# A change to a kernel

A Trainium2 kernel in raw Bass. Each change is traced through the code before it is run; then its result is given, and at the end why.

## The inputs

From the reference program:

~~~python
D_MODEL = 1024
BATCH = 1
SEQ = 256
DEPTH = 1
DEC_BATCH = 8
DEC_SEQ = 1
PAST_LEN = 1024
PAGE_SIZE = 128
N_HEADS = 16
N_KV_HEADS = 2
HEAD_DIM = 64
GROUP = N_HEADS // N_KV_HEADS
WINDOW = 128
ATTN_W = N_HEADS * HEAD_DIM
KV_W = N_KV_HEADS * HEAD_DIM
D_RNN = 1280
N_RNN_BLOCKS = 10
RNN_BLOCK = D_RNN // N_RNN_BLOCKS
CONV_W = 4
LRU_C = 8.0
N_EXPERTS = 32
TOP_K = 4
D_FF = 1024
SWIGLU_LIMIT = 7.0
SWIGLU_ALPHA = 1.702
MOE_BLOCK = 128
LN_EPS = 1e-5
DEEPNORM_ALPHA = (2 * DEPTH) ** 0.25
DEEPNORM_BETA = (8 * DEPTH) ** -0.25
PROJ_SPLITS = [ATTN_W, KV_W, KV_W, D_RNN, D_RNN, D_MODEL, D_MODEL]
PROJ_W = sum(PROJ_SPLITS)
kernel_name = "hybrid_swa_rglru_moe_deepnorm_step"
~~~

## The kernel

This version passes the check below. Parts that the changes do not touch are left out, as marked.

~~~python
from collections import namedtuple
from contextlib import ExitStack
import numpy as np
import concourse.bass as bass
from concourse import mybir
F32 = mybir.dt.float32
F32R = mybir.dt.float32r
I32 = mybir.dt.int32
ALU = mybir.AluOpType
ACT = mybir.ActivationFunctionType
AX = mybir.AxisListType
P = 128
D = 1024
SEQ, DECB = 256, 8
T = SEQ + DECB
KD = D // P
TILES = [(0, 128), (128, 128), (256, 8)]
NH, NKV, HD = 16, 2, 64
# ... lines 19 to 21 left out
DR = 1280
RT = DR // P
CONV = 4
NE, TOPK, DFF = 32, 4, 1024
FT = 2 * DFF // P
LIMIT, SALPHA = 7.0, 1.702
ALPHA = 2.0 ** 0.25
EPS = 1e-5
PROJ = D + 2 * KVW + 2 * DR + 2 * D
CAP = 64
# ... lines 32 to 35 left out
NSTAT = 30
# ... lines 37 to 42 left out
SLOT = 2048
UPP = 4
PER = 6
NP = 10
XS = 64
LAST_PARTS = ((0, 2), (2, 3), (3, 4))
FIRST = ((0, 2), (2, 4), (4, 8))
C_ID, C_TRI = 0, 128
# ... lines 51 to 91 left out
    chunks, tiles = [], []
# ... lines 93 to 110 left out
    for n, (name, idx, _, _) in enumerate(tiles):
# ... lines 112 to 124 left out
def build(nc, a):
    chunks, tiles, order, NPC = plan()
# ... lines 127 to 133 left out
    with ExitStack() as whole:
        def sb(name, shape, dt=F32, scope=whole):
            return scope.enter_context(nc.sbuf_tensor(name, shape, dt))
        def sem(name):
            return whole.enter_context(nc.semaphore(name))
        pair = [whole.enter_context(nc.psum_tensor(f"pair{i}", [P, 2, 512], F32)) for i in range(4)]
        bank = [pair[i // 2][:, i % 2, :] for i in range(8)]
        GLU, LIN, GATH, TURN, ACTT, DOWN, SPOS, SGATE = bank
        const = sb("const", [P, C_KEEP])
        ident = const[:, C_ID:C_ID + P]
# ... lines 144 to 149 left out
        bx = sb("bx", [P, D])
# ... lines 151 to 162 left out
        sums = sb("sums", [P, 4])
# ... lines 164 to 227 left out
        xg = sb("xg", [P, 4, 2, CAP], scope=late)
        at = sb("at", [P, 4, 2, CAP], scope=late)
# ... lines 230 to 234 left out
        bsel = sb("bsel", [P, CAP], scope=late)
        gsb = sb("gsb", [P, 512], scope=late)
        sig = sb("sig", [P, 512], scope=late)
        lsb = sb("lsb", [P, 512], scope=late)
# ... lines 239 to 329 left out
        table_done = sem("table_done")
        table_ready = sem("table_ready")
        kv_stored = sem("kv_stored")
        bup_loaded = sem("bup_loaded")
        ln2_loaded = sem("ln2_loaded")
        half_used = sem("half_used")
        first_refill = sem("first_refill")
        last_part = [sem(f"last_part{i}") for i in range(len(LAST_PARTS))]
# ... lines 338 to 343 stand in the diff
        matched = sem("matched")
        bsel_ready = sem("bsel_ready")
        gathered = sem("gathered")
        gx_ready = sem("gx_ready")
        gx_turned = sem("gx_turned")
        xg_ready = sem("xg_ready")
        gt_ready = sem("gt_ready")
        presummed = sem("presummed")
        glu_done = sem("glu_done")
        glu_taken = sem("glu_taken")
        sig_ready = sem("sig_ready")
        gs_ready = sem("gs_ready")
        lin_taken = sem("lin_taken")
        act_ready = sem("act_ready")
        act_turned = sem("act_turned")
        at_ready = sem("at_ready")
        y_ready = sem("y_ready")
        combined = sem("combined")
        added = sem("added")
# ... lines 363 to 385 left out
        Blk = namedtuple("Blk", "first k last")
        LOOP_PAIR = NSTAT * PER
        def after(blk):
            return Blk(blk.first + 1, blk.k, False)
        def count(blk, per, extra):
            value = blk.first * per + extra
            return value if blk.k is None else blk.k * per + value
        def place(blk, i):
            if blk.last:
                q = LOOP_PAIR + PER + i
                rounds = blk.k + q // NP if q >= LOOP_PAIR + NP else q // NP + 1
            else:
                q = blk.first * PER + i
                rounds = q // NP + 1 if blk.k is None else blk.k + (q // NP + 1)
            return ring[q % NP], ring_loaded[q % NP], rounds * 16
# ... lines 401 to 404 left out
        EARLY = 5
        CH_ATT, CH_RNN = 24, 28
        X1_TO = ((4, 0), (5, 0), (4, 0), (5, 0), (1, 256))
        ORDER = (2, 0, 1)
        QUARTER = D // 4
        QUARTER_TO = (6, 2, 7, 1)
        RAW_TO = (0, 2, 0, 2)
# ... lines 412 to 418 stand in the diff
        def _(sp):
            wao = flat("w_attn_out").rearrange("(k p) n -> p k n", p=P)
            wro = flat("w_rnn_out").rearrange("(k p) n -> p k n", p=P)
            w_up = a["w_up"].rearrange("l e d n -> (l e d) n")
            w_down = a["w_down"].rearrange("l e d n -> (l e d) n")
            def used(c):
                if c < NPC:
# ... lines 426 to 432 left out
                else:
                    sp.wait_ge(x1_ready, 4)
            def expert_pair(blk, i, row0):
                dst, landed, _ = place(blk, i)
                if i < UPP:
                    src, k = w_up[bass.ds(row0 + i * 2 * P, 2 * P), :], 2
                else:
# ... lines 440 to 445 stand in the diff
                        w_down[bass.ds(row0 + (i - UPP) * 4 * P, 4 * P), :].rearrange("(p k) n -> p k n", p=P))
            for c, (kind, at0) in enumerate(chunks):
                if c >= RING:
                    used(c - RING)
                if kind == "win":
                    n0 = 0
                    if c == 0:
                        for i, ((k0, k1), done) in enumerate(zip(FIRST, first_part)):
                            sp.dma_start(slot(c)[:, k0 * 256:k1 * 256], a[f"w_first{i}"]).then_inc(done, 16)
# ... lines 455 to 468 left out
                for dst, src in pieces:
                    sp.dma_start(dst, src).then_inc(loaded[c % RING], 16)
                if c == 2:
                    sp.dma_start(ident, a["consts"][:, C_ID:C_ID + P]).then_inc(s_ident, 16)
# ... lines 473 to 476 left out
                if c == RING:
# ... lines 478 to 480 left out
                    sp.dma_start(bx[XS:XS + DECB, :], a["x_sample"][:, 0, :]).then_inc(s_x[2], 16)
                if c == RING + 1:
# ... lines 483 to 486 left out
                    for g in range(2):
                        sp.dma_start(bx[g * NE:(g + 1) * NE, :], flat("b_up")[:, g * DFF:(g + 1) * DFF]).then_inc(bup_loaded, 16)
                if c == CH_ATT:
# ... lines 490 to 493 left out
                    expert_pair(Blk(0, None, False), 0, 0)
                if CH_RNN <= c < CH_RNN + EARLY - 1:
                    sp.wait_ge(y_rnn_ready, 1)
                    sp.wait_ge(pack_ready, 1)
                    expert_pair(Blk(0, None, False), c - CH_RNN + 1, 0)
            sp.wait_ge(merged_ready, 8)
            sp.wait_ge(pack_stored, 16)
            for b in range(NSTAT):
                for i in range(PER):
                    q = b * PER + i
                    if q < EARLY:
                        continue
                    if q > NP:
                        sp.wait_ge(used_up, q - NP + 1)
# ... lines 508 to 511 left out
                    if q == 3 * PER:
# ... lines 513 to 516 left out
                    if q == NP:
                        dst, src = refill_parts(Blk(b, None, False), i, b * D)
                        sp.wait_ge(half_used, 1)
                        sp.dma_start(dst[:, 0:2, :], src[:, 0:2, :]).then_inc(first_refill, 16)
                        sp.wait_ge(used_up, 1)
                        sp.dma_start(dst[:, 2:4, :], src[:, 2:4, :]).then_inc(place(Blk(b, None, False), i)[1], 16)
                        continue
                    expert_pair(Blk(b, None, False), i, b * D)
# ... lines 525 to 527 left out
            with sp.Fori(0, n) as k:
                e = sp.value_load(tablei[0:1, bass.ds(column + k, 1)], min_val=0, max_val=NE - 1)
                row0 = e * D
                for i in range(PER):
                    sp.wait_ge(used_up, k * PER + ((NSTAT - 1) * PER + i + 1))
                    expert_pair(Blk(NSTAT, k, False), i, row0)
            for i in range(PER):
                q = LOOP_PAIR + PER + i
                if q < LOOP_PAIR + NP:
# ... lines 537 to 548 stand in the diff
            for q in range(4):
                c = slice(q * QUARTER, (q + 1) * QUARTER)
                for i, name in enumerate(("ln2_g", "ln2_b")):
                    sp.dma_start(ln2[32 * q:32 * q + 32, 2 * D + i * QUARTER:2 * D + (i + 1) * QUARTER],
                                 a[name][:, c].partition_broadcast(32)).then_inc(ln2_loaded, 16)
            for t in range(2):
                sp.wait_ge(fin_ready, t + 1)
                sp.dma_start(a["o_yp"][0, t * P:(t + 1) * P, :], tokens(t)).then_inc(y_out, 16)
            sp.wait_ge(fin_ready, 3)
            sp.dma_start(a["o_ys"], lsb[:, 0:QUARTER]).then_inc(y_out, 16)
            sp.wait_ge(y_out, 48)
        @block.gpsimd
        def _(pool):
# ... lines 562 to 577 left out
        def _(act):
            for i, (k0, k1) in enumerate(FIRST):
                act.dma_start(xT[:, k0:k1, :], a[f"xT{i}"]).then_inc(s_xT[i], 16)
            act.wait_ge(warm_ready, 1)
            act.activation(warm[:, :], warm[:, :], ACT.Copy)
            def turned_x(g, frm, col, ready, value, done):
                act.wait_ge(ready, value)
                if g < 4:
                    t, d0 = g // 2, 4 * (g % 2)
                    act.activation(xT[:, d0:d0 + 4, t * P:(t + 1) * P],
                                   bank[frm][:, :].rearrange("p (d n) -> p d n", d=4), ACT.Copy).then_inc(done, 1)
                else:
                    act.activation(xT[:, :, SEQ:T], bank[frm][:, col:col + 64].rearrange("p (d n) -> p d n", d=KD),
                                   ACT.Copy).then_inc(done, 1)
            def exps(n):
                act.wait_ge(max_ready, n + 2)
                for par_ in range(2):
                    h = 2 * n + par_
                    for blk, c in ((0, slice(0, 128)), (1, slice(128, 384))):
# ... lines 597 to 600 left out
            for what, n in order:
                if what == "tile":
                    name, idx, _, _ = tiles[n]
                    ps = bank[n % 4][:, 0:T]
                    act.wait_ge(tile_done, n + 1)
                    if name == "kv":
                        ins = act.activation((kT if idx == 0 else vT)[:, :], ps, ACT.Copy)
                    elif name == "q":
                        ins = act.activation(qT[:, idx, :], ps, ACT.Copy, scale=HD ** -0.5)
                    elif name == "xr":
                        act.activation(xrp[:, idx, 3:3 + SEQ], ps[:, 0:SEQ], ACT.Copy)
                        ins = act.activation(xrs[:, idx, :], ps[:, SEQ:T], ACT.Copy)
                    elif name in ("r", "i"):
# ... lines 614 to 616 left out
                        ins = act.activation((rg if name == "r" else ig)[:, idx, :], ps, ACT.Identity,
                                             bias=par[:, col:col + 1])
                    else:
                        ins = act.activation({"yr": yr, "ga": ga, "gb": gb}[name][:, idx, :], ps, ACT.Copy)
                    ins.then_inc(tile_evac, 1)
                elif what == "kvturn":
                    act.wait_ge(lam_in, 1)
                    act.activation(lamt[:, 2, :], lamt[:, 1, :], ACT.Exp, scale=-1.0).then_inc(lam_exp, 1)
# ... lines 625 to 627 left out
                    act.activation(v8[:, :], bank[7][0:DECB, 0:P], ACT.Copy).then_inc(kv_ready, 1)
# ... lines 629 to 645 left out
                elif what == "gate" and n == 0:
                    act.wait_ge(tile_evac, N_GATES)
                    act.activation(rg[:, :, :], rg[:, :, :], ACT.Sigmoid).then_inc(gates_done, 1)
# ... lines 649 to 653 left out
                    act.activation(ig[:, :, :], ig[:, :, :], ACT.Sigmoid).then_inc(gates_done, 1)
# ... lines 655 to 660 left out
                elif what == "gate":
                    act.wait_ge(ratio_ready, 1)
                    act.activation(sg[:, :, :], sg[:, :, :], ACT.Sqrt, scale=2.0).then_inc(root_done, 1)
# ... lines 664 to 667 left out
                elif what == "sample":
# ... lines 669 to 672 left out
                    elif n == 3:
                        act.wait_ge(s_pv, 1)
                        act.activation(o8, bank[5][:, 0:256].rearrange("p (i k) -> p i k", i=2), ACT.Copy).then_inc(s_oc, 1)
            act.wait_ge(tile_evac, NT1)
            act.activation(ga[:, :, :], ga[:, :, :], ACT.Sigmoid).then_inc(gates_done, 1)
            act.activation(gb[:, :, :], gb[:, :, :], ACT.Sigmoid).then_inc(gates_done, 1)
            def root(t, ready, value, done):
                r = rows_of(t)
                act.wait_ge(ready, value)
                act.activation(sd[r, t:t + 1], mv[r, t, 1:2], ACT.Sqrt, bias=epsc[r, :]).then_inc(done, 1)
# ... lines 683 to 690 left out
            for q in range(4):
                act.activation(small[:, q * QUARTER:(q + 1) * QUARTER], bank[1][32 * q:32 * q + DECB, 0:QUARTER], ACT.Copy)\
# ... lines 693 to 698 left out
            for q in range(4):
                act.wait_ge(raw_turned, q + 1)
                act.activation(xT[:, 2 * q:2 * q + 2, P:SEQ], bank[RAW_TO[q]][:, 0:256].rearrange("p (d n) -> p d n", d=2),
                               ACT.Copy).then_inc(raw_copied, 1)
# ... lines 703 to 705 left out
            def take_gather(blk):
                act.wait_ge(gathered, count(blk, 1, 1))
                act.activation(gx[:, :], GATH[:, :], ACT.Copy).then_inc(gx_ready, 1)
            def take_turned(blk):
                act.wait_ge(gx_turned, count(blk, 1, 1))
                act.activation(xg[:, :, :, :].rearrange("p j h n -> p (j h n)"), TURN[:, :], ACT.Copy)\
                    .then_inc(xg_ready, 1)
            def take_y(blk):
                act.wait_ge(used_up, count(blk, PER, PER))
                act.activation(ysb[:, :], DOWN[:, :], ACT.Copy).then_inc(y_ready, 1)
            def sigmoid(blk):
                act.wait_ge(glu_taken, count(blk, 1, 1))
                act.activation(sig[:, :], gsb[:, :], ACT.Sigmoid, scale=SALPHA).then_inc(sig_ready, 1)
            def take_act(blk):
                act.wait_ge(act_turned, count(blk, 1, 1))
                act.activation(at[:, :, :, :].rearrange("p j h n -> p (j h n)"), ACTT[:, :], ACT.Copy)\
                    .then_inc(at_ready, 1)
            def run(blk):
                sigmoid(blk)
                take_act(blk)
# ... lines 726 to 728 left out
            take_gather(Blk(0, None, False))
            turned_x1(2, 4)
            take_turned(Blk(0, None, False))
            turned_x1(3, 5)
            act.activation(warm[:, :], warm[:, :], ACT.Sigmoid)
            for b in range(NSTAT):
                run(Blk(b, None, False))
            act.wait_ge(table_ready, 1)
            n = loop_count(act)
# ... lines 738 to 746 stand in the diff
                                      bias=0.0 if bias is None else bias, accum_out=to)
            x1 = pair[FINAL[1]][:, :, :].rearrange("p a n -> p (a n)")
            act.wait_ge(final_done, 2)
            moved_sum(x1, tokens(1), negm2[:, 0:1], -1.0 / D, None).then_inc(own_sum, 1)
            root(0, var2_ready, 1, sd2_ready)
            act.wait_ge(own_sum, 1)
            moved_sum(x1, tokens(1), sums[:, 1:2], 1.0, negm2[:, 0:1]).then_inc(own_sum, 1)
            act.wait_ge(final_done, 3)
            moved_sum(QUARTERS, gsb[:, 0:QUARTER], sums[:, 2:3], -1.0 / D, None).then_inc(part_summed, 1)
            act.wait_ge(own_sum, 2)
            act.activation(sd[:, 1:2], sums[:, 1:2], ACT.Sqrt, scale=1.0 / D, bias=epsc[:, :]).then_inc(sd2_ready, 1)
            act.wait_ge(all_summed, 1)
            act.activation(negm2[:, 1:2], LIN[:, 0:1], ACT.Copy).then_inc(own_sum, 1)
            act.wait_ge(own_sum, 3)
            act.wait_ge(part_summed, 1)
            moved_sum(QUARTERS, gsb[:, 0:QUARTER], sums[:, 3:4], 1.0, negm2[:, 1:2]).then_inc(part_summed, 1)
            act.wait_ge(all_summed, 2)
            act.activation(sd[:, 2:3], LIN[:, 8:9], ACT.Sqrt, scale=1.0 / D, bias=epsc[:, :]).then_inc(sd2_ready, 1)
        @block.tensor
        def _(pe):
            def stay_busy(n):
                for _ in range(n):
                    pe.matmul(bank[7][:, 0:P], ones[:, :], ones[:, :], start=True, stop=True)
            def turn_x(g, to, col, done):
                if g < 4:
                    t, d0 = g // 2, 4 * (g % 2)
                    for j in range(4):
                        last = pe.transpose(bank[to][:, j * P:(j + 1) * P], xtok[:, t, (d0 + j) * P:(d0 + j + 1) * P],
                                            ident)
                else:
                    r = rows_of(2)
                    for d in range(KD):
                        last = pe.transpose(bank[to][:, col + d * 8:col + d * 8 + 8], bx[r, d * P:(d + 1) * P], ident[r, r])
                last.then_inc(done, 1)
            pe.wait_ge(ones_ready, 1)
            stay_busy(8)
            def scores(n):
# ... lines 784 to 787 left out
                for q0, c0, width in ((0, 0, 128), (P, 128, 256)):
                    for par_ in range(2):
                        r = slice(par_ * 64, par_ * 64 + 64)
# ... lines 791 to 793 left out
            def weigh(n):
# ... lines 795 to 797 left out
                for to, blk, part, first, last in ((6, 0, 0, True, True), (7, 0, 1, True, False), (7, 1, 2, False, True)):
                    for par_ in range(2):
                        ins = pe.matmul(bank[to][par_ * 64:par_ * 64 + 64, 384:512], vtok[:, blk, g * HD:(g + 1) * HD],
                                        pT[:, par_, part * P:(part + 1) * P], start=first, stop=last)
                ins.then_inc(pv_done, 1)
# ... lines 803 to 821 left out
            for what, n in order:
# ... lines 823 to 841 left out
                elif what == "kvturn":
# ... lines 843 to 846 left out
                    pe.transpose(bank[7][0:DECB, 0:P], vT[:, SEQ:T], ident).then_inc(kv_turned, 1)
# ... lines 848 to 886 left out
            for m in range(16):
# ... lines 888 to 891 left out
                if m < 8:
                    c, half = CH_AO + m // 2, m % 2
                    w, src, kk = slot(c).rearrange("p (k n) -> p k n", k=KD), oT, KD
                else:
                    c, half = CH_RO + m - 8, 0
                    w, src, kk = slot(c)[:, 0:DR].rearrange("p (k n) -> p k n", k=RT), yr, RT
# ... lines 898 to 1018 left out
            def gather_tile(t, first, last):
                for h in range(2):
                    ins = pe.matmul(GATH[h * CAP:(h + 1) * CAP, :], onehot[:, t, :], xtok[:, t, h * 512:(h + 1) * 512],
                                    start=first, stop=last)
                return ins
            def gather(blk):
                pe.wait_ge(onehot_ready, count(blk, 1, 1))
                gather_tile(0, True, False)
                gather_tile(1, False, False)
            def row_group(g, to, first, last):
                r = slice(32 * g, 32 * g + 32)
                for h in range(2):
                    ins = pe.matmul(to[h * CAP:(h + 1) * CAP, :], bsel[r, :], bx[r, h * 512:(h + 1) * 512],
                                    start=first, stop=last)
                return ins
            def biases_and_samples():
                row_group(0, GLU, True, False)
                row_group(1, LIN, True, False)
                row_group(2, GATH, False, True).then_inc(gathered, 1)
            def routes():
                r = slice(96, 128)
                for c, to in ((0, SPOS), (512, SGATE)):
                    for h in range(2):
                        last = pe.matmul(to[h * CAP:(h + 1) * CAP, 0:T], bsel[r, :], bx[r, c:c + T], start=True, stop=True)
# ... lines 1043 to 1046 left out
            def turn_gathered(blk):
                pe.wait_ge(gx_ready, count(blk, 1, 1))
                for j in range(4):
                    first = (j // 2) * 2 * P + j % 2
                    last = pe.transpose(TURN[:, j * P:(j + 1) * P], gx[:, first:first + 2 * P - 1:2], ident)
                last.then_inc(gx_turned, 1)
            def landed(blk, i):
                _, s, value = place(blk, i)
                pe.wait_ge(s, value)
            def up_rows(blk, i, row, to, first_col):
                w, _, _ = place(blk, i)
                for h in range(2):
                    c = row * 2 * DFF + first_col + h * 512
                    last = pe.matmul(to[h * CAP:(h + 1) * CAP, :], xg[:, 2 * (i % 2) + row, i // 2, :], w[:, c:c + 512],
                                     start=False, stop=i == UPP - 1 and row == 1)
                return last
            def up(blk, i):
                landed(blk, i)
                for row in range(2):
                    up_rows(blk, i, row, GLU, 0)
                    last = up_rows(blk, i, row, LIN, DFF)
                    if blk.first == 0 and i == 0 and row == 0:
                        last.then_inc(half_used, 1)
                last.then_inc(used_up, 1)
            def up_end(blk):
                landed(blk, 2)
                up_rows(blk, 2, 0, GLU, 0)
                up_rows(blk, 2, 1, GLU, 0)
                up_rows(blk, 2, 0, LIN, DFF)
                landed(blk, 3)
                up_rows(blk, 3, 0, GLU, 0)
                up_rows(blk, 3, 1, GLU, 0).then_inc(glu_done, 1)
                up_rows(blk, 2, 1, LIN, DFF).then_inc(used_up, 1)
                up_rows(blk, 3, 0, LIN, DFF)
                up_rows(blk, 3, 1, LIN, DFF).then_inc(used_up, 1)
            def turn_act(blk):
                pe.wait_ge(act_ready, count(blk, 1, 1))
                for j in range(4):
                    last = pe.transpose(ACTT[:, j * P:(j + 1) * P], lsb[:, j:4 * P:4], ident)
# ... lines 1086 to 1099 stand in the diff
                                         start=i == UPP and kk == 0, stop=i == PER - 1 and kk == 3)
                last.then_inc(used_up, 1)
            def combine(blk, with_biases=False):
                pe.wait_ge(y_ready, count(blk, 1, 0))
                pe.wait_ge(gt_ready, count(blk, 1, 0))
                pe.wait_ge(gnew_ready, count(blk, 1, 1))
                if with_biases:
                    pe.wait_ge(biases_loaded, 32)
                def biases(j):
                    for h in range(2):
                        r = slice(h * NE, (h + 1) * NE)
# ... lines 1111 to 1115 left out
                for j in range(4):
                    if j == 3:
                        pe.wait_ge(added, count(blk, 4, -3))
                        if with_biases:
                            biases(3)
                    for h in range(2):
                        last = pe.matmul(pair[ADD_PAIR[j]][:, h, 0:T], ysb[h * CAP:(h + 1) * CAP, j * P:(j + 1) * P],
                                         gt[h * CAP:(h + 1) * CAP, :], start=not with_biases, stop=True)
                    last.then_inc(combined, 1)
            def run(blk, step=None, stepped=None):
                pe.wait_ge(xg_ready, count(blk, 1, 1))
                up(blk, 0)
# ... lines 1128 to 1131 left out
                up(blk, 1)
# ... lines 1133 to 1138 left out
                up_end(blk)
                if blk.first > 0:
                    pe.wait_ge(added, count(blk, 4, 0))
                gather(after(blk))
                pe.wait_ge(bsel_ready, count(blk, 1, 2))
                pe.wait_ge(lin_taken, count(blk, 1, 1))
                turn_act(blk)
# ... lines 1146 to 1149 left out
                pe.wait_ge(at_ready, count(blk, 1, 1))
                down(blk, UPP)
                turn_gathered(after(blk))
                down(blk, UPP + 1)
            begin = Blk(0, None, False)
# ... lines 1155 to 1161 left out
            row_group(0, GLU, True, False)
            row_group(1, LIN, True, False)
# ... lines 1164 to 1170 left out
            run(Blk(1, None, False), count_tokens, over_ready)
            run(Blk(2, None, False), place_extra, extra_ready)
            run(Blk(3, None, False), extra_table, table_ready)
            for b in range(4, NSTAT):
                run(Blk(b, None, False))
            n = loop_count(pe)
            with pe.Fori(0, n) as k:
                run(Blk(NSTAT, k, False))
            def presum(t):
                t0, _ = TILES[t]
                for h in range(2):
                    for j in range(4):
                        pe.matmul(pair[FINAL[t]][:, h, j * P:(j + 1) * P], yT[:, j, h, t0:t0 + P], ident,
                                  start=j == 0, stop=False)
            def presum_quarters():
                for k in range(2):
                    for q in range(4):
                        pe.matmul(QUARTERS[32 * q:32 * q + 32, k * P:(k + 1) * P], xT[:, 2 * q + k, T - 32:T], ident,
                                  start=k == 0, stop=False)
            def last_block(t):
                t0, _ = TILES[t]
                for h in range(2):
                    last = pe.matmul(pair[FINAL[t]][:, h, :], gt[h * CAP:(h + 1) * CAP, t0:t0 + P],
                                     ysb[h * CAP:(h + 1) * CAP, :], start=False, stop=True)
                last.then_inc(final_done, 1)
            def last_quarters():
                for q in (0, 2, 1, 3):
                    r, c = slice(q // 2 * CAP, q // 2 * CAP + CAP), q % 2 * QUARTER
                    last = pe.matmul(QUARTERS[32 * q:32 * q + 32, :], gt[r, T - 32:T], ysb[r, c:c + QUARTER],
# ... lines 1200 to 1219 stand in the diff
            last_block(1)
            last_quarters()
            pe.wait_ge(across_ready, 1)
            for i in range(2):
                pe.wait_ge(part_summed, i + 1)
                pe.matmul(LIN[:, 8 * i:8 * i + 1], across, sums[:, 2 + i:3 + i], start=True, stop=True)\
                    .then_inc(all_summed, 1)
        @block.vector
        def _(dve):
            steps = [0]
            def link(ins):
                steps[0] += 1
                ins.then_inc(v, 1)
# ... lines 1233 to 1235 left out
            dve.memset(bx[XS:XS + 32, :], 0.0).then_inc(x_cleared, 1)
# ... lines 1237 to 1268 left out
            SEGS = ((0, slice(0, 128)), (1, slice(128, 384)))
            def maxima(n):
# ... lines 1271 to 1280 left out
                h = slice(2 * n, 2 * n + 2)
# ... lines 1282 to 1294 left out
            def conv(n):
# ... lines 1296 to 1302 left out
                for j in range(1, CONV):
                    dve.scalar_tensor_tensor(out=o, in0=xrp[:, n, j:j + SEQ], scalar=w(j), in1=o,
                                             op0=ALU.mult, op1=ALU.add)
                    src = stat[:, n, j:24:3] if j < 3 else xrs[:, n, :]
                    ins = dve.scalar_tensor_tensor(out=os_, in0=src, scalar=w(j), in1=os_, op0=ALU.mult, op1=ALU.add)
                    if j < CONV - 1:
                        link(ins)
                    else:
                        ins.then_inc(conv_ready, 1)
            def recurrence():
                dve.wait_ge(s_bd, 32)
                for i, (to, by) in enumerate(((wc, gain_f), (wb, offset_f))):
                    link(dve.tensor_tensor(to, wr[:, :, :], by.unsqueeze(2).broadcast_to([P, KD, NE]), ALU.mult))
                    ins = dve.tensor_reduce(wsum[:, i * NE:(i + 1) * NE], to.rearrange("p k e -> p e k"), AX.X, ALU.add)
                ins.then_inc(wsum_ready, 1)
# ... lines 1318 to 1336 left out
            for what, n in order:
# ... lines 1338 to 1343 left out
                elif what == "sample" and n == 0:
# ... lines 1345 to 1348 left out
                    for g in range(2):
                        for q in range(2):
                            src = qT[q * 64:q * 64 + 64, 4 * g:4 * g + 4, SEQ:T].rearrange("p f b -> p b f")
# ... lines 1352 to 1370 left out
                elif what == "sample" and n == 4:
                    dve.wait_ge(s_ot, 1)
                    ps = bank[4][:, 0:256].rearrange("p (b h) -> p b h", b=DECB)
                    for g in range(2):
                        for q in range(2):
                            dst = oT[q * 64:q * 64 + 64, 4 * g:4 * g + 4, SEQ:T].rearrange("p f b -> p b f")
# ... lines 1377 to 1405 left out
            def normalise(t, value, parts):
# ... lines 1407 to 1411 left out
                for part in range(parts):
                    c = slice(part * w, (part + 1) * w)
                    ins = dve.scalar_tensor_tensor(out=x[:, c], in0=x[:, c], scalar=mv[r, t, 0:1], in1=gains[r, c],
# ... lines 1415 to 1491 left out
            def select_rows(column):
                dve.tensor_scalar(bsel[:, :], key, posc[:, bass.ds(column, 1)], None, ALU.is_equal).then_inc(bsel_ready, 1)
# ... lines 1494 to 1523 left out
            softmax(rows_of(2), slice(2, 3), 3).then_inc(gates_ready, 1)
            softmax(slice(0, P), slice(0, 2), 3).then_inc(gates_ready, 1)
# ... lines 1526 to 1528 left out
            def next_rows(blk, column):
                dve.wait_ge(gathered, count(blk, 1, 1))
                one_hot(column)
                dve.wait_ge(spread, count(blk, 1, 1))
                select_rows(column)
            def take_routes(blk, column):
                dve.wait_ge(spread, count(blk, 1, 1))
                dve.wait_ge(gt_ready, count(blk, 1, 0))
                dve.tensor_scalar(gnew[:, :], SPOS[:, 0:T], slotc[:, bass.ds(column, 1)], None,
                                  ALU.is_equal).then_inc(matched, 1)
                dve.wait_ge(matched, count(blk, 1, 1))
                dve.tensor_tensor(gnew[:, :], gnew[:, :], SGATE[:, 0:T], ALU.mult).then_inc(gnew_ready, 1)
            def adds(blk):
                for j in range(4):
                    dve.wait_ge(combined, count(blk, 4, j - 3))
                    y, more = yT[:, j, :, :], pair[ADD_PAIR[j]][:, :, 0:T]
                    if blk.first == 1:
                        ins = dve.scalar_tensor_tensor(out=y, in0=y, scalar=ALPHA, in1=more, op0=ALU.mult, op1=ALU.add)
                    else:
                        ins = dve.tensor_tensor(y, y, more, ALU.add)
                    ins.then_inc(added, 1)
            def copy_gates(blk):
                dve.wait_ge(gnew_ready, count(blk, 1, 1))
                dve.tensor_copy(gt[:, :], gnew[:, :]).then_inc(gt_ready, 1)
            def activate(blk):
                dve.wait_ge(glu_done, count(blk, 1, 1))
                dve.tensor_scalar(gsb[:, :], GLU[:, :], LIMIT, None, ALU.min).then_inc(glu_taken, 1)
                dve.wait_ge(sig_ready, count(blk, 1, 1))
                dve.wait_ge(glu_taken, count(blk, 1, 1))
                dve.tensor_tensor(gsb[:, :], gsb[:, :], sig[:, :], ALU.mult).then_inc(gs_ready, 1)
                dve.wait_ge(used_up, count(blk, PER, UPP))
                dve.tensor_scalar(lsb[:, :], LIN[:, :], LIMIT, -LIMIT, ALU.min, ALU.max).then_inc(lin_taken, 1)
                dve.wait_ge(lin_taken, count(blk, 1, 1))
                dve.wait_ge(gs_ready, count(blk, 1, 1))
                dve.scalar_tensor_tensor(out=lsb[:, :], in0=lsb[:, :], scalar=1.0, in1=gsb[:, :],
                                         op0=ALU.add, op1=ALU.mult).then_inc(act_ready, 1)
            def run(blk, column, step=None):
# ... lines 1566 to 1570 left out
                activate(blk)
                take_routes(after(blk), column)
            begin = Blk(0, None, False)
            dve.wait_ge(routes_turned, 1)
            dve.tensor_copy(bx[96:128, 0:T], ACTT[0:NE, 0:T]).then_inc(routes_copied, 1)
            dve.tensor_copy(bx[96:128, 512:512 + T], DOWN[0:NE, 0:T]).then_inc(routes_copied, 1)
            dve.tensor_copy(posmT, ACTT[0:NE, 0:T]).then_inc(routes_copied, 1)
            for h in range(2):
                dve.tensor_copy(gateT[h * NE:(h + 1) * NE, :], DOWN[0:NE, 0:T]).then_inc(routes_copied, 1)
# ... lines 1580 to 1585 left out
            activate(begin)
            take_routes(after(begin), 1)
            def over_tokens():
                dve.wait_ge(count_done, 1)
                tokens_in = GATH[0:NE, 0:1]
                link(dve.tensor_scalar(ov[:, 2:3], tokens_in, float(CAP), None, ALU.is_gt))
                for j in range(2, 5):
                    link(dve.scalar_tensor_tensor(out=ov[:, j + 1:j + 2], in0=tokens_in, scalar=float(j * CAP),
                                                  in1=ov[:, j:j + 1], op0=ALU.is_gt, op1=ALU.add))
                dve.tensor_tensor(ov[:, 1:2], ov[:, 5:6], const[0:NE, C_FIRST:C_FIRST + 1], ALU.add).then_inc(over_ready, 1)
            def place_over():
# ... lines 1597 to 1608 left out
                link(dve.tensor_scalar(shift, shift, -float(CAP), -float(CAP), ALU.mult, ALU.add))
                dve.tensor_tensor(shift, shift, ohw[:, 1, :], ALU.mult).then_inc(extra_ready, 1)
            def take_table():
                dve.wait_ge(table_done, 1)
                for t in range(3):
                    link(dve.tensor_copy(columns(t)[:, NSTAT:C_LAST], GATH[rows_of(t), t * NLOOP:(t + 1) * NLOOP]))
                for r in (slice(0, XS), slice(96, P)):
                    link(dve.tensor_copy(posc[r, NSTAT:C_LAST], TURN[r, 0:NLOOP]))
                link(dve.tensor_tensor(slotc[:, NSTAT:C_LAST], slotc[:, NSTAT:C_LAST], TURN[:, 32:32 + NLOOP], ALU.subtract))
                dve.tensor_copy(tablei[0:1, 0:NLOOP], TURN[0:1, 0:NLOOP]).then_inc(table_ready, 1)
            run(Blk(1, None, False), 2, over_tokens)
            run(Blk(2, None, False), 3, place_over)
            run(Blk(3, None, False), 4, take_table)
            for b in range(4, NSTAT - 1):
                run(Blk(b, None, False), b + 1)
            dve.wait_ge(table_ready, 1)
            n = loop_count(dve)
            column = loop_column(dve)
            run(Blk(NSTAT - 1, None, False), column + NSTAT)
            with dve.Fori(0, n) as k:
                run(Blk(NSTAT, k, False), k + (column + (NSTAT + 1)))
# ... lines 1630 to 1637 stand in the diff
            for q in range(1, 4):
                last = dve.tensor_copy(across[:, 32 * q:32 * q + 32], across[:, 0:32])
            last.then_inc(across_ready, 1)
            flat = lambda t: pair[FINAL[t]][:, :, :].rearrange("p a n -> p (a n)")
            def centred(out, x, less_mean, op, gains):
                return dve.scalar_tensor_tensor(out=out, in0=x, scalar=less_mean, in1=gains, op0=op, op1=ALU.mult)
            def scaled(t, out, offsets):
                dve.wait_ge(sd2_ready, t + 1)
# ... lines 1646 to 1660 left out
            link(centred(lsb[:, 0:QUARTER], QUARTERS, negm2[:, 1:2], ALU.add, ln2[:, 2 * D:2 * D + QUARTER]))
            scaled(2, lsb[:, 0:QUARTER], ln2[:, 2 * D + QUARTER:2 * D + 2 * QUARTER])
INS = ["x_prompt", "x_sample", "cache_k", "cache_v", "state_conv", "attn_sinks", "rg_wa", "rg_wx", "w_attn_out", "w_rnn_out", "ln1_g", "ln1_b",
       "w_router", "b_router", "w_up", "b_up", "w_down", "b_down", "ln2_g", "ln2_b"]
# ... lines 1665 to 1667 left out
def layouts(x):
    by_feature = lambda rows: np.reshape(rows, (-1, RT, P)).transpose(2, 1, 0)
    tokens = np.concatenate([x["x_prompt"][0], x["x_sample"][:, 0]])
    vectors = np.concatenate([np.reshape(x[n][0], (-1, P)) for n in ("conv_w", "conv_b", "rg_ba", "rg_bx", "rg_lambda")])
    states = np.concatenate([np.reshape(x["state_conv"][0], (-1, DR)), x["state_h"][0]])
    sinks = np.zeros((P, 1), np.float32)
    for h in range(NH):
        sinks[h::32, 0] = x["attn_sinks"][0, h]
    turned = tokens.T.reshape(KD, P, T).transpose(1, 0, 2)
    w_tiled = x["w_in"][0].reshape(KD, P, PROJ // 256, 256).transpose(2, 1, 0, 3)
    pieces = {}
# ... lines 1679 to 1685 stand in the diff
            "small": np.concatenate([vectors.T, by_feature(states).reshape(P, RT * 32), sinks,
                                     x["ln1_g"][0].reshape(KD, P).T, x["ln1_b"][0].reshape(KD, P).T], 1),
            "consts": constants()}
def kernel(**inputs):
    import concourse.bacc as bacc
    from concourse.bass_utils import run_bass_kernel_spmd
    nc = bacc.Bacc("TRN2", target_bir_lowering=False, num_devices=1)
# ... lines 1693 to 1702 left out
    out = {name: r.results[0]["out_" + name] for name, _ in OUTS}
    kT = out["o_kT"].reshape(P, P + DECB)
    pack = out["o_pack"].reshape(P, RT, 20).transpose(2, 1, 0).reshape(20, DR)
    ks, cs = out["o_ks"].copy(), out["o_cs"].copy()
    ks[0, :, WIN - 1] = kT[:, P:].T.reshape(DECB, NKV, HD)
    cs[0, :, CONV - 2] = pack[4:12]
    ys = out["o_ys"].reshape(4, 32, D // 4)[:, 32 - DECB:].transpose(1, 0, 2).reshape(DECB, 1, D)
    return (out["o_yp"], ys, kT[:, 0:P].T.reshape(1, 1, WIN, NKV, HD), out["o_vp"],
            pack[0:3].reshape(1, 1, CONV - 1, DR), pack[3:4].reshape(1, 1, DR), ks, out["o_vs"], cs,
            pack[12:20].reshape(1, DECB, DR))
~~~

## The check

Each version is built for the chip and then run in the instruction-level simulator with its race detector on. The run must end, and the outputs must be finite and agree with the reference within bounds. A version can fail by a data race, a semaphore race, a deadlock, NaN or inf, wrong values, a read of memory that it has not written, or a refusal by the build. The simulator fills memory that was never written with NaN and refuses most reads of bytes that still belong to an earlier tile.

## Change 1, to the kernel above

~~~diff
--- before.py
+++ after.py
@@ -338,6 +338,7 @@
         v = sem("v")
         ring_loaded = [sem(f"ring_loaded{i}") for i in range(NP)]
         used_up = sem("used_up")
+        glu_biased = sem("glu_biased")
         onehot_ready = sem("onehot_ready")
         spread = sem("spread")
         gnew_ready = sem("gnew_ready")
@@ -412,7 +413,9 @@
         small = gb[XS:XS + DECB, :, :].rearrange("p a b -> p (a b)")[:, 0:D]
         ADD_PAIR = (2, 1, 3, 2)
         FINAL = (1, 3)
-        QUARTERS = GLU[:, 0:D // 4]
+        QUARTERS = GLU[:, 2 * P:2 * P + D // 4]
+        half_cols = lambda f: slice(f * QUARTER, (f + 1) * QUARTER)
+        glu_lin = lambda f: ((GLU[:, 0:QUARTER], LIN[:, 0:QUARTER]), (ACTT[:, 0:QUARTER], ACTT[:, QUARTER:2 * QUARTER]))[f]
         across = gnew[:, 0:P]
         block = whole.enter_context(nc.Block())
         @block.sync
@@ -440,6 +443,13 @@
                     src, k = w_down[bass.ds(row0 + (i - UPP) * 4 * P, 4 * P), :], 4
                 sp.dma_start(dst.rearrange("p (k n) -> p k n", k=k),
                              src.rearrange("(p k) n -> p k n", p=P)).then_inc(landed, 16)
+            def last_pair(blk, i):
+                dst, landed, _ = place(blk, i)
+                if i < PER - 1:
+                    sp.dma_start(dst, a["up_last"][i] if i < UPP else a["down_last"][i - UPP]).then_inc(landed, 16)
+                    return
+                for (k0, k1), done in zip(LAST_PARTS, last_part):
+                    sp.dma_start(dst[:, k0 * D:k1 * D], a["down_last"][i - UPP][:, k0 * D:k1 * D]).then_inc(done, 16)
             def refill_parts(blk, i, row0):
                 dst, _, _ = place(blk, i)
                 return (dst.rearrange("p (k n) -> p k n", k=4),
@@ -537,12 +547,7 @@
                     sp.wait_ge(used_up, q - NP + 1)
                 else:
                     sp.wait_ge(used_up, n * PER + ((NSTAT - 1) * PER + q - LOOP_PAIR - NP + 1))
-                if i == PER - 1:
-                    dst, src = refill_parts(Blk(NSTAT, n, True), i, (NE - 1) * D)
-                    for (k0, k1), done in zip(LAST_PARTS, last_part):
-                        sp.dma_start(dst[:, k0:k1, :], src[:, k0:k1, :]).then_inc(done, 16)
-                else:
-                    expert_pair(Blk(NSTAT, n, True), i, (NE - 1) * D)
+                last_pair(Blk(NSTAT, n, True), i)
             sp.wait_ge(used_up, n * PER + ((NSTAT - 1) * PER + LN2_PAIR + 1))
             sp.dma_start(ln2[:, 0:D], a["ln2_g"].partition_broadcast(P)).then_inc(ln2_loaded, 16)
             sp.dma_start(ln2[:, D:2 * D], a["ln2_b"].partition_broadcast(P)).then_inc(ln2_loaded, 16)
@@ -738,9 +743,18 @@
             with act.Fori(0, n) as k:
                 run(Blk(NSTAT, k, False))
             end = Blk(NSTAT, n, True)
-            sigmoid(end)
+            def half_sigmoid(f):
+                act.wait_ge(glu_taken, count(end, 1, 1 + f))
+                act.activation(sig[:, half_cols(f)], gsb[:, half_cols(f)], ACT.Sigmoid, scale=SALPHA).then_inc(sig_ready, 1)
+            def take_half_act(f):
+                act.wait_ge(act_turned, count(end, 1, 1 + f))
+                act.activation(at[:, 2 * f:2 * f + 2, :, :].rearrange("p j h n -> p (j h n)"), bank[f][:, 0:2 * P], ACT.Copy)\
+                    .then_inc(at_ready, 1)
+            half_sigmoid(0)
+            take_half_act(0)
+            half_sigmoid(1)
             act.activation(warm[:, :], warm[:, :], ACT.Sqrt)
-            take_act(end)
+            take_half_act(1)
             take_y(end)
             def moved_sum(src, out, to, scale, bias):
                 return act.activation(out, src, ACT.Identity if bias is None else ACT.Square, scale=scale,
@@ -1086,14 +1100,10 @@
                 last.then_inc(act_turned, 1)
             def down(blk, i):
                 w, _, _ = place(blk, i)
-                final = blk.last and i == PER - 1
-                if not final:
-                    landed(blk, i)
+                landed(blk, i)
                 if blk.first == 1 and i == NP - PER:
                     pe.wait_ge(first_refill, 16)
                 for kk in range(4):
-                    if final and kk in [k0 for k0, _ in LAST_PARTS]:
-                        pe.wait_ge(last_part[[k0 for k0, _ in LAST_PARTS].index(kk)], 16)
                     for h in range(2):
                         last = pe.matmul(DOWN[h * CAP:(h + 1) * CAP, :], at[:, kk, i - UPP, :],
                                          w[:, kk * D + h * 512:kk * D + (h + 1) * 512],
@@ -1200,20 +1210,66 @@
                                      start=False, stop=True)
                 last.then_inc(final_done, 1)
             end = Blk(NSTAT, n, True)
+            def half_up(u, groups):
+                w, _, _ = place(end, u)
+                for g in groups:
+                    to = glu_lin(u // 2)[g]
+                    for r in range(4):
+                        i, row = 2 * (u % 2) + r // 2, r % 2
+                        for h in range(2):
+                            c = (r * 2 + g) * 512 + h * QUARTER
+                            last = pe.matmul(to[h * CAP:(h + 1) * CAP, :], xg[:, 2 * (i % 2) + row, i // 2, :],
+                                             w[:, c:c + QUARTER], start=False, stop=u % 2 == 1 and r == 3 and (u == 1 or g == 1))
+                return last
+            def half_bias(g):
+                r = slice(32 * g, 32 * g + 32)
+                for h in range(2):
+                    ins = pe.matmul(glu_lin(1)[g][h * CAP:(h + 1) * CAP, :], bsel[r, :],
+                                    bx[r, h * 512 + QUARTER:(h + 1) * 512], start=g == 0, stop=False)
+                return ins
+            def half_turn(f):
+                pe.wait_ge(act_ready, count(end, 1, 1 + f))
+                c = half_cols(f)
+                for j in range(2):
+                    last = pe.transpose(bank[f][:, j * P:(j + 1) * P], lsb[:, c.start + j:c.stop:2], ident)
+                last.then_inc(act_turned, 1)
+            def half_down(f):
+                w, _, _ = place(end, UPP + f)
+                if f == 0:
+                    landed(end, UPP)
+                pe.wait_ge(at_ready, count(end, 1, 1 + f))
+                starts = [k0 for k0, _ in LAST_PARTS]
+                for k in range(4):
+                    if f == 1 and k in starts:
+                        pe.wait_ge(last_part[starts.index(k)], 16)
+                    for h in range(2):
+                        last = pe.matmul(DOWN[h * CAP:(h + 1) * CAP, :], at[:, 2 * f + k % 2, k // 2, :],
+                                         w[:, k * D + h * 512:k * D + (h + 1) * 512],
+                                         start=f == 0 and k == 0, stop=f == 1 and k == 3)
+                last.then_inc(used_up, 1)
             pe.wait_ge(xg_ready, count(end, 1, 1))
-            up(end, 0)
+            landed(end, 0)
+            half_up(0, (0, 1)).then_inc(used_up, 1)
             combine(end)
-            up(end, 1)
+            landed(end, 1)
+            half_up(1, (0,)).then_inc(glu_done, 1)
+            half_up(1, (1,)).then_inc(used_up, 1)
             pe.wait_ge(added, count(end, 4, 0))
+            half_bias(0).then_inc(glu_biased, 1)
             presum(0)
-            up_end(end)
-            pe.wait_ge(glu_taken, count(end, 1, 1))
+            pe.wait_ge(glu_biased, 1)
+            half_bias(1)
+            landed(end, 2)
+            half_up(2, (0, 1)).then_inc(used_up, 1)
+            half_turn(0)
             presum(1)
+            pe.wait_ge(at_ready, count(end, 1, 1))
             presum_quarters()
-            turn_act(end)
-            pe.wait_ge(at_ready, count(end, 1, 1))
-            down(end, UPP)
-            down(end, UPP + 1)
+            landed(end, 3)
+            half_up(3, (0, 1)).then_inc(used_up, 1)
+            half_down(0)
+            half_turn(1)
+            half_down(1)
             pe.wait_ge(y_ready, count(end, 1, 1))
             pe.wait_ge(gt_ready, count(end, 1, 1))
             last_block(0)
@@ -1630,8 +1686,26 @@
             end = Blk(NSTAT, n, True)
             adds(end)
             copy_gates(end)
-            activate(end)
-            dve.wait_ge(act_ready, count(end, 1, 1))
+            def half_activate(f):
+                c = half_cols(f)
+                glu, lin = glu_lin(f)
+                if f == 0:
+                    dve.wait_ge(glu_done, count(end, 1, 1))
+                else:
+                    dve.wait_ge(used_up, count(end, PER, UPP))
+                dve.tensor_scalar(gsb[:, c], glu, LIMIT, None, ALU.min).then_inc(glu_taken, 1)
+                dve.wait_ge(sig_ready, count(end, 1, 1 + f))
+                dve.wait_ge(glu_taken, count(end, 1, 1 + f))
+                dve.tensor_tensor(gsb[:, c], gsb[:, c], sig[:, c], ALU.mult).then_inc(gs_ready, 1)
+                dve.wait_ge(used_up, count(end, PER, 2 + 2 * f))
+                dve.tensor_scalar(lsb[:, c], lin, LIMIT, -LIMIT, ALU.min, ALU.max).then_inc(lin_taken, 1)
+                dve.wait_ge(lin_taken, count(end, 1, 1 + f))
+                dve.wait_ge(gs_ready, count(end, 1, 1 + f))
+                dve.scalar_tensor_tensor(out=lsb[:, c], in0=lsb[:, c], scalar=1.0, in1=gsb[:, c],
+                                         op0=ALU.add, op1=ALU.mult).then_inc(act_ready, 1)
+            half_activate(0)
+            half_activate(1)
+            dve.wait_ge(act_ready, count(end, 1, 2))
             link(dve.tensor_tensor(across[:, 0:32], ident[:, 0:32], ident[:, 32:64], ALU.add))
             link(dve.tensor_tensor(across[:, 0:32], across[:, 0:32], ident[:, 64:96], ALU.add))
             link(dve.tensor_tensor(across[:, 0:32], across[:, 0:32], ident[:, 96:128], ALU.add))
@@ -1679,7 +1753,11 @@
     for i, (k0, k1) in enumerate(FIRST):
         pieces[f"xT{i}"] = turned[:, k0:k1]
         pieces[f"w_first{i}"] = w_tiled[D // 256, :, k0:k1].reshape(P, -1)
+    up = x["w_up"][0, NE - 1].reshape(2, 2, P, 2, 2, 2, 2, D // 4)
+    down = x["w_down"][0, NE - 1].reshape(2, 2, P, 2, D)
     return {**pieces,
+            "up_last": up.transpose(6, 0, 2, 1, 3, 4, 5, 7).reshape(4, P, 2 * SLOT),
+            "down_last": down.transpose(1, 2, 0, 3, 4).reshape(2, P, 2 * SLOT),
             "kcT": x["cache_k"][0].reshape(DECB, WIN, KVW).transpose(2, 0, 1),
             "w_tiled": w_tiled.reshape(-1, P, KD * 256),
             "w_out_tiled": x["w_out"][0].reshape(KD, P, 4, 256).transpose(2, 1, 0, 3).reshape(4, P, KD * 256),
~~~

### Trace

1. The hunks in order.
- A semaphore `glu_biased` is added.
- `QUARTERS` moves to GLU columns 256:512. `half_cols` and `glu_lin` are new: half 0 is GLU/LIN columns 0:256 (banks 0, 1), and half 1 is the two halves of ACTT (bank 4).
- `last_pair` on SP loads `up_last`/`down_last` into ring slots.
- The last block's loads call `last_pair`.
- ACT: `half_sigmoid` and `take_half_act`, the latter reading `bank[f][:, 0:256]`.
- `down` loses its final-block branch.
- PE: `half_up`, `half_bias`, `half_turn`, `half_down` and a new order for the end block.
- DVE: `half_activate` twice, then `act_ready` at 2.
- Host: `up_last` [4,128,4096] and `down_last` [2,128,4096].

2. Up weights. `reshape(2, 2, P, 2, 2, 2, 2, D // 4)` splits row as i_hi·512 + i_lo·256 + 2p + row, and column as g·1024 + h·512 + f·256 + n. After `transpose(6, 0, 2, 1, 3, 4, 5, 7)` the piece index is u = 2f + i_hi and the free order is (i_lo, row, g, h, n). `half_up` uses i = 2(u%2) + r//2, row = r%2, c = (2r+g)·512 + h·256. For u=0, r=0, g=0, h=1, c=256; for u=3, r=3, g=1, h=1, c=3840, ending at 4096. Both agree. The stationary operand `xg[:, 2 * (i % 2) + row, i // 2, :]` is `up_rows`' own, whose row order i·256 + 2p + row is the one `expert_pair` loads. The values agree.

3. Down weights and the turn. `lsb[:, c.start + j:c.stop:2]` takes 128 columns, so partition p of turn j holds feature h·512 + f·256 + 2p + j. `take_half_act` puts it at `at[:, 2f + j, h]`. `down.transpose(1, 2, 0, 3, 4)` gives piece f with k = 2h + j. `half_down` uses `at[:, 2 * f + k % 2, k // 2, :]` with `w[:, k * D + ...]`: k=3 gives j=1, h=1. The pairing holds, and four k by 1024 fill 4096 columns.

4. Loads. Sources `a["up_last"][i]` are [128,4096], matching the slot that `up_rows` indexes to 4096. `place` for the last block gives q = 186..191, slots 6,7,8,9,0,1. Pairs 0 to 4 increment the slot's semaphore by 16, as `landed(end, 0..3)` and `landed(end, UPP)` expect. Pair 5 uses `last_part`, with column ranges 0:2048, 2048:3072, 3072:4096; `half_down(1)` waits at k=0, 2, 3 for them. The tensor declarations for the new names lie in lines left out (1693 to 1702), so they cannot be checked.

5. Does `used_up` still count six? `half_up(0)` 1, second group of `half_up(1)` 2, `half_up(2)` 3, `half_up(3)` 4, two `half_down` 6. `take_y` waits `count(blk, PER, PER)`, met. Pairs are released in order 0..5, so the SP waits keep their meaning. `half_activate(0)` reads LIN at count 2, `half_activate(1)` reads bank 4 at count 4, each after the relevant last matmul.

6. Biases. GLU and LIN half 0 are seeded by full-width `row_group`; the issue for the end block is in left-out lines of the previous `run`, untouched. For half 1, `half_bias(0)` has `start=True` on partitions 0:64 and 64:128, clearing bank 4 in all four quadrants and writing columns 0:256. `half_bias(1)` has `start=False` on 256:512: the Trainium skill's PSUM page says a matmul without `first_mm` overwrites where the bit is clear, so stale combine data is not added. The bias slice `h * 512 + QUARTER:(h + 1) * 512` is f=1. Good.

7. Row tiles. `half_bias(0)` uses rows 0:32, `half_bias(1)` rows 32:64, both into bank 4. The skill's PSUM page forbids different row tiles in one bank at once. `half_bias(0).then_inc(glu_biased, 1)` sits on the second matmul and `pe.wait_ge(glu_biased, 1)` precedes `half_bias(1)`; the TensorE page has matmuls complete in program order, so one increment covers both. The next writer, `half_up(2)`, contracts all 128 rows and so is in another tiling mode than the 32-row biases; the PSUM page's collision is between different row tiles of one tiling mode.

8. Is bank 4 free at `half_bias(0)`? `combine` used pair 2 (banks 4, 5) at j=0 and j=3. `added` at `count(end, 4, 0)` is the end block's fourth add, since `adds` for block 1 runs to 4. Previous ACTT reads ended before the previous `y_ready`. DOWN in bank 5 is free for the same reasons, and `half_down(0)` starts both halves at k=0 only.

9. Bank 0. DVE reads GLU 0:256 after `glu_done`; PE next writes there in `half_turn(0)`, after `act_ready` at +1, which follows that read. ACT copies `bank[0][:, 0:256]`. `presum_quarters` then starts a new group at columns 256:384, clearing bits across the whole bank. Could that spoil the turned half? `pe.wait_ge(at_ready, count(end, 1, 1))` stands before it, so the copy is finished, and bits are not data. The old f=1 bias in 256:512 is overwritten: k=0 by start, k=1 because its bits were cleared quadrant by quadrant. No later write with `start=True` hits bank 0 on printed lines before `last_quarters`.

10. Bank 1. `half_turn(1)` waits `act_ready` at +2, past DVE's LIN read in half 0. ACT copies it before `at_ready` +2; the later `LIN[:, 0:1]` matmuls come after `part_summed`, on the far side of `half_down(1)`. No engine pair meets there. The same holds for bank 4: after `half_up(3)` PE never writes it again on the printed end path.

11. Group ends. GLU and LIN half 0 stop at u=1, r=3. In bank 4 only g=1 stops at u=3, after g=0. Both share bank and quadrants, opened by a single start, so the last matmul closes the region before DVE reads at count 4.

12. SBUF halves. gsb, sig and lsb use columns f·256:(f+1)·256. DVE's multiply of gsb waits `sig_ready`, so ACT has read it. `take_half_act(1)` writes `at[:, 2:4]` while `half_down(0)` reads `at[:, 0:2]`. Later use of gsb 0:256 by `moved_sum` follows `final_done`, which follows both `at_ready` increments. `across` overwrites gnew after `act_ready` +2, and `copy_gates` precedes on the same queue with completion waits between.

13. Deadlock? ACT order is sigmoid 0, take 0, sigmoid 1, take 1. PE reaches `half_turn(0)` with `used_up` +3 already issued; DVE half 0 needs only +2 and `sig_ready` +1. `at_ready` +1 then releases PE into `half_up(3)`, whose count +4 releases DVE half 1, then sigmoid 1, `half_turn(1)`, take 1, `half_down(1)`. SP's loads wait only on earlier blocks. No cycle appears. Each signalling semaphore in the end block has one incrementing engine.

14. Leftover waits. The removed `glu_taken` wait before `presum_quarters` protected GLU when QUARTERS sat at columns 0:256; the `at_ready` wait is later in that chain and replaces it. `refill_parts` remains used for q == NP. PSUM operands of DVE: one per instruction. Extra SBUF and PSUM memory is none; one semaphore is added.

15. Weighing. Layouts, counts and bank hand-overs all close. The riskiest new access is `presum_quarters` into bank 0 beside the turned half, closed by `pe.wait_ge(at_ready, count(end, 1, 1))`. What remains uncertain is the left-out declaration of the new inputs and the simulator's view of a partial row tile followed by a full one. The forecast is a pass.

Verdict before the run: it passes the check (chance of passing: 85 in 100).

### Result

The version passed the check. It also gave the right result on a Trainium2 chip.

## Why change 1 passed

A near version failed with a data race:

~~~text
PsumBankConflict: PSUM bank conflict (core 0): PE WRITE(pair2) and the earlier PE WRITE(pair2) both use PSUM bank 4, partitions 0-31, and nothing orders them: the earlier instruction is PE instruction #3331 and engine PE is only synchronized with PE instructions through #3314. PSUM collision: two Tensor Engine matmuls from different row tiles (stationary operands at SBUF partitions 0 and 32, tiling mode 32x64) write the same PSUM bank quadrant (partitions 0-63 and 0-63) without ordering. The PE array runs different row tiles of one tiling mode concurrently; on trn2 this is NRT error 1004 (PSUM_COLLISION) at 4 or more fp32 columns per matmul and silently wrong sums at 1-2 columns.
[cut]
~~~

From that version to this one:

~~~diff
--- before.py
+++ after.py
@@ -339,4 +339,5 @@
         ring_loaded = [sem(f"ring_loaded{i}") for i in range(NP)]
         used_up = sem("used_up")
+        glu_biased = sem("glu_biased")
         onehot_ready = sem("onehot_ready")
         spread = sem("spread")
@@ -1221,10 +1222,10 @@
                                              w[:, c:c + QUARTER], start=False, stop=u % 2 == 1 and r == 3 and (u == 1 or g == 1))
                 return last
-            def half_biases():
-                for g in range(2):
-                    r = slice(32 * g, 32 * g + 32)
-                    for h in range(2):
-                        pe.matmul(glu_lin(1)[g][h * CAP:(h + 1) * CAP, :], bsel[r, :],
-                                  bx[r, h * 512 + QUARTER:(h + 1) * 512], start=g == 0, stop=False)
+            def half_bias(g):
+                r = slice(32 * g, 32 * g + 32)
+                for h in range(2):
+                    ins = pe.matmul(glu_lin(1)[g][h * CAP:(h + 1) * CAP, :], bsel[r, :],
+                                    bx[r, h * 512 + QUARTER:(h + 1) * 512], start=g == 0, stop=False)
+                return ins
             def half_turn(f):
                 pe.wait_ge(act_ready, count(end, 1, 1 + f))
@@ -1255,6 +1256,8 @@
             half_up(1, (1,)).then_inc(used_up, 1)
             pe.wait_ge(added, count(end, 4, 0))
-            half_biases()
+            half_bias(0).then_inc(glu_biased, 1)
             presum(0)
+            pe.wait_ge(glu_biased, 1)
+            half_bias(1)
             landed(end, 2)
             half_up(2, (0, 1)).then_inc(used_up, 1)
~~~

The easiest place to break is bank 4, where the GLU and LIN biases of the last block's second half now both land. `glu_lin(1)` gives `ACTT[:, 0:QUARTER]` and `ACTT[:, QUARTER:2 * QUARTER]`, one bank. `half_bias(0)` multiplies from `bsel` rows 0:32 and `half_bias(1)` from rows 32:64, so they are different row tiles writing the same quadrants.

The PSUM page states the rule: different row tiles may not access one bank at the same time, and software must order them. Disjoint columns do not help.

Here `half_bias(0).then_inc(glu_biased, 1)` marks completion and `pe.wait_ge(glu_biased, 1)` holds `half_bias(1)`; `presum(0)`, which writes pair 1, fills the gap.

The near version issued the same four matmuls in `half_biases()`, with no semaphore between the groups. Its message names exactly this: pair2, bank 4, stationary operands at partitions 0 and 32, mode 32x64, unordered. The differing lines are the split, the increment and the wait.

In the kernel before the change, the seeds `row_group(0, GLU, True, False)` and `row_group(1, LIN, True, False)` went to separate banks, 0 and 1, so this pair needed no wait. The chip run of this version also gave the right result.

The trace in hindsight. The forecast was right, and step 7 decided it by quoting the increment and the wait. Its point that "matmuls complete in program order" justifies one increment on the second matmul; it is the wait that separates the row tiles.

Step 9 holds: `presum_quarters` has `start=k == 0` for all four q, one per quadrant, and each clears only its own quadrant, so no sum is lost; after it no printed write with `start=True` hits bank 0 before `last_quarters`.

Step 4 left the declarations of the new inputs open, and step 6 the seeding of the end block. The pass settles both for the simulator, and the chip result for the chip.

To carry over. When accumulation groups that had separate PSUM banks are packed into one, compare the start partitions and the tiling modes of their matmuls; different row tiles of one tiling mode in one bank and quadrant need a completion wait or an explicit drain between them, even at disjoint columns.
